# A change to a kernel

A Trainium2 kernel in raw Bass. Each change is traced through the code before it is run; then its result is given, and at the end why.

## The inputs

From the reference program:

~~~python
D_MODEL = 1024
BATCH = 1
SEQ = 512
DEPTH = 2
DEC_BATCH = 8
DEC_SEQ = 4
PAST_LEN = 1024
PAGE_SIZE = 128
HA_HEADS = 4
HA_DK = 128
HA_DV = 128
HB_HEADS = 8
HB_DIM = 64
HC_HEADS = 4
HC_DK = 128
HC_DV = 128
CONV_W = 4
PEER_HEADS = 8
PEER_TOPK = 16
N_KEYS = 128
N_EXPERTS = N_KEYS * N_KEYS
PEER_QDIM = 256
LIN_CHUNK = 64
Q_BLOCK = 128
PEER_BLOCK = 128
EPS = 1e-6
A_W = HA_HEADS * HA_DK
A_V = HA_HEADS * HA_DV
B_W = HB_HEADS * HB_DIM
C_K = HC_HEADS * HC_DK
C_V = HC_HEADS * HC_DV
CONV_CH = 2 * C_K + C_V
IN_WIDTH = 2 * A_W + 2 * A_V + 3 * B_W + HB_HEADS + 2 * C_K + 2 * C_V + 2 * HC_HEADS + 3 * D_MODEL
kernel_name = "hybrid_hgrn2_fox_gdn_peer_adaln_step"
~~~

The reference program's inputs, by name, type and shape:

~~~text
x_prompt: float32 [1, 512, 1024]
x_sample: float32 [8, 4, 1024]
c_prompt: float32 [1, 1024]
c_sample: float32 [8, 1024]
cache_fox_k: float32 [2, 80, 128, 8, 64]
cache_fox_v: float32 [2, 80, 128, 8, 64]
cache_fox_logf: float32 [2, 80, 128, 8]
page_table: int32 [8, 8]
state_hgrn: float32 [2, 8, 4, 128, 128]
state_gdn: float32 [2, 8, 4, 128, 128]
state_gdn_conv: float32 [2, 8, 3, 1536]
w_ada: float32 [2, 1024, 6144]
b_ada: float32 [2, 6144]
norm_mix: float32 [2, 1024]
norm_ffn: float32 [2, 1024]
w_in: float32 [2, 1024, 8720]
hgrn_lb_logits: float32 [2, 512]
hgrn_norm: float32 [2, 128]
fox_b_f: float32 [2, 8]
fox_q_norm: float32 [2, 64]
fox_k_norm: float32 [2, 64]
gdn_conv_w: float32 [2, 4, 1536]
gdn_a_log: float32 [2, 4]
gdn_dt_bias: float32 [2, 4]
gdn_norm: float32 [2, 128]
w_br_a: float32 [2, 512, 1024]
w_br_b: float32 [2, 512, 1024]
w_br_c: float32 [2, 512, 1024]
w_out: float32 [2, 1024, 1024]
peer_w_q: float32 [2, 1024, 2048]
peer_keys: float32 [2, 2, 128, 128]
peer_u: float32 [2, 16384, 1024]
peer_v: float32 [2, 16384, 1024]
~~~

## The kernel

This version passes the check below. Parts that the changes do not touch are left out, as marked.

~~~python
import itertools
import numpy as np
import concourse.bass as bass
from concourse import mybir
ALU = mybir.AluOpType
ACT = mybir.ActivationFunctionType
F32 = mybir.dt.float32
U32 = mybir.dt.uint32
I32 = mybir.dt.int32
AX = mybir.AxisListType
P = 128
DM = 1024
DC = DM // P
# ... lines 14 to 16 left out
T = TP + TSA
HT = T // 2
NT = TP // P
H = 4
# ... lines 21 to 24 left out
NK = 128
# ... lines 26 to 32 left out
RING = 4
G_ADA, G_Z, G_GT, G_LM, G_BR, G_OUT, G_Q = 4, 11, 6, 8, 4, 2, 4
# ... lines 35 to 38 left out
B_Q = B_OUT + G_OUT
G_W = B_Q + G_Q
G_U, G_V = 32, 32
# ... lines 42 to 54 left out
    for t_, (kind, n) in enumerate(LATE):
# ... lines 56 to 61 left out
LATE_HALVES = [(m, s) for m, s in enumerate(LATE_STEPS) if s and s[4] == 0]
# ... lines 63 to 72 left out
def gate_tile(n):
    return (W_GT * RING) + n // 3 * 5 + (0, 2, 3)[n % 3]
def branch_tile(n):
    return (W_GT * RING) + n // 2 * 5 + (1, 4)[n % 2]
# ... lines 77 to 89 left out
    _o += _w
NPR = _o
C_CN = NSLOT * T
C_W = C_CN + NCN
NTILE = 13
C_SQ = C_W + NTILE * 512
# ... lines 96 to 102 stand in the diff
BLOCKS = (0, 2, 3, 1, 4)
PCOL = (TD, TD + P, 0, P, TG)
GCOL = {0: 0, 1: P, 4: 2 * P, 2: 288, 3: 288 + P}
C_SC = 36 * T
C_IN2 = 89 * TG
C_SVI = 106 * TG
C_CD = C_SVI + 2176
C_TK = C_CD + 2048
N_U1, N_U2, N_U3 = 54, 54, 20
U_FIRST, U_AT_OUT = 18, N_U1 + 24
U_OPEN = -(-N_U3 // RING) * RING + RING
assert N_U1 % 3 == N_U2 % 3 == 0 and N_U1 + N_U2 + N_U3 == NK and C_SC + 3 * DM <= C_IN2 and C_IN2 + 3 * DM <= C_SVI
assert C_IX + TG <= NAR and C_TK + 11 * P <= C_UO and C_UO + 3 * DM <= NK * TD
def row_order():
# ... lines 117 to 131 stand in the diff
LAST_DOT = {b: max(RANK[n] for n in V_ROWS if ROWS[n][0] == "u" and ROWS[n][1] == b) for b in (0, 1)}
def shape_constants():
    s, t = np.arange(P)[:, None], np.arange(P)[None, :]
    x = s ^ t
    c = np.zeros((P, NCN), np.float32)
    def put(name, a):
# ... lines 138 to 160 left out
    rows = np.arange(64)[:, None, None]
# ... lines 162 to 170 left out
def build(nc, a, o):
    sb = lambda name, shape, dt=F32: nc.alloc_sbuf_tensor(name, shape, dt)
    AR = sb("arena", [P, NAR])
    xT = sb("xT", [P, DC, T])
    hflat = sb("hT", [P, DC * T])
    hT = hflat[:, :].rearrange("p (c t) -> p c t", c=DC)
    hD = hflat[:, 0:DC * TD].rearrange("p (c t) -> p c t", c=DC)
    hG = hflat[:, DC * TD:DC * T].rearrange("p (c t) -> p c t", c=DC)
    ring = sb("ring", [P, RING, DC, P])
    ident = sb("ident", [P, P])
    ones = sb("ones", [P, P])
    iota = sb("iota", [P, P])
# ... lines 183 to 188 left out
    epsc = sb("epsc", [P, 3])
    rs8 = sb("rs8", [P, 2, HB])
    PS = nc.alloc_psum_tensor("PS", [P, 8, 512], F32)
# ... lines 192 to 201 left out
    KBETA, QE = Is, GAs
# ... lines 203 to 206 left out
    MT = AR[0:9, 0:6 * DM]
# ... lines 208 to 210 left out
    pair = lambda b: PS[:, b:b + 2, 0:HT]
    WB = AR[:, 0:NK * TD].rearrange("p (i t) -> p i t", t=TD)
    WBt = AR[:, 0:NK * TD].rearrange("p (i t) -> p t i", t=TD)
    ROf = RO[:, :, :].rearrange("p j t -> p (j t)")
    ROd = ROf[:, 0:3 * TD].rearrange("p (j t) -> p j t", j=3)
    GW = ROf[:, 3 * TD:3 * TD + 544]
# ... lines 217 to 227 stand in the diff
    vlaid = vrows.rearrange("(g r j) (d n) -> g d j r n", r=8, j=NK, n=P)
    urows = nc.dram_tensor("u_rows", [NK * NK, DM], F32, kind="Internal").ap()
    ulaid = urows.rearrange("(i e f) (a n) -> i a f e n", e=4, f=32, n=2 * P)
    TABLE = {"u": urows, "v": vrows}
    u_tile = lambda m: m + N_U3 if m < N_U1 + N_U2 else m - N_U1 - N_U2
    def u_in(m):
        o_ = (36 * T if m < N_U1 else C_IN2) + DM * (m % 3)
        return AR[:, o_:o_ + DM]
    def u_out(m):
        o_ = ((C_W + 5 * 512, C_W + 7 * 512, 44 * T) if m < N_U1 else (C_UO, C_UO + DM, C_UO + 2 * DM))[m % 3]
        return AR[:, o_:o_ + DM]
# ... lines 239 to 242 left out
    GST = [SQ[2][:, 0:HT], SQ[2][:, HT:T]]
    GIN = [ZALL[:, 20 + b, :] for b in range(6)]
    HST = [wide(2 * b, 1024).rearrange("p (a n) -> p a n", a=2) for b in range(2)]
    GST2 = [KBETA[:, 2 * b:2 * b + 2, 0:512] for b in range(2)]
    state = lambda st, q: st[:, q // 4, (q % 4) * P:(q % 4 + 1) * P]
    HTK = {0: PS[:, 0:2, :], 1: PS[:, 4:6, :]}
# ... lines 249 to 256 stand in the diff
    RC = sb("RC", [P, 4])
    rtmp = sb("rtmp", [P, 34])
    SM = rtmp
    CO = RO[:, 2, 0:324].rearrange("p (n t) -> p n t", n=12)
    iota16 = iota[:, 0:16]
    BF = [hflat[:, TP * h:TP * (h + 1)] for h in range(HB)]
# ... lines 263 to 266 left out
    class Sig:
        def __init__(self, name, n, first=0):
            self.sem, self.n, self.first, self.name = nc.alloc_semaphore(name), n, first, name
        def at(self, l, k):
            return l * self.n + (k + self.first)
    sem = nc.alloc_semaphore
    ring_full = [sem(f"ring_full{s}") for s in range(RING)]
    ring_used = [sem(f"ring_used{s}") for s in range(RING)]
# ... lines 275 to 323 left out
    sc_mm, sc_s, sc_us = Sig("key_scores_mm", 9), Sig("key_scores_ready", 9), Sig("key_scores_used", 9)
    tk_v, sx_e, rt_v = Sig("best_centred", 1), Sig("best_exp", 1), Sig("routes_ready", 1)
    vn_ld = Sig("v_rows_laid", 16 * NK)
    ul_ld = [Sig(f"u_tile_loaded{b}", 16 * (N_U1 + N_U2) // 3) for b in range(3)]
    ut_v = Sig("u_tile_turned", NK)
    us_st = [Sig(f"u_tile_stored{b}", 64 * len(range(b, NK, 3))) for b in range(3)]
# ... lines 330 to 340 stand in the diff
    PTAB = RO[0:1, 2, 448:512].bitcast(I32)
    LG = AR[:, 6 * T:6 * T + 1056]
    k_pages = lambda q: AR[:, 12 * T + (q % 2) * 4096:12 * T + (q % 2 + 1) * 4096].rearrange("p (c s) -> p c s", c=4)
    QBD = AR[:, 4 * T:4 * T + 1024].rearrange("p (q c m) -> p q c m", q=NSEQ, c=4)
    seq_probs = lambda q: wide(7 + 3 * (q % 2), 1056)
    PTS = [W[0][:, 0:288], W[1][:, 0:288]]
# ... lines 347 to 350 left out
    def v_page(q, pg):
        if q % 2:
            return hflat[:, pg * 512:(pg + 1) * 512]
        o_ = (28 if pg < 4 else 44) * T + pg % 4 * 512
        return AR[:, o_:o_ + 512]
    def tiles_in(l, k):
        return (l * G_ALL + k + 1) * 16
    def tiles_used(l, k):
        return l * G_ALL + k + 1
# ... lines 360 to 362 left out
    def _(sp):
        with sp.Fori(0, L) as l:
            with sp.Fori(0, B_Z) as k:
                for s in range(RING):
                    sp.wait_ge(ring_used[s], l * G_ALL + k)
                    sp.dma_start(ring[:, s, :, :], a["wst"][(l * G_W + k) * RING + s]).then_inc(ring_full[s], 16)
            for n in range(G_Z * RING):
                k, s = B_Z + n // RING, n % RING
                sp.wait_ge(ring_used[s], l * G_ALL + k)
                sp.dma_start(ring[:, s, :, :], a["wst"][(l * G_W + W_Z + Z_ORDER[n // RING]) * RING + s]).then_inc(ring_full[s], 16)
            def gate_store(t_, hf):
# ... lines 374 to 376 left out
                sp.dma_start(gate_rows[LATE[t_][1]][:, hf * HT:(hf + 1) * HT], GST[hf]).then_inc(gt_st[hf].sem, 16)
            def branch_load(n):
                sp.wait_ge(ring_used[n % 4], l * G_ALL + B_BR + n // 4)
                sp.dma_start(ring[:, n % 4, :, :], a["wst"][l * (G_W * RING) + branch_tile(n)]).then_inc(ring_full[n % 4], 16)
            for t_ in range(NLZ, len(LATE) + 4):
                for m in range(NK * (t_ - NLZ) // (len(LATE) + 4 - NLZ), NK * (t_ - NLZ + 1) // (len(LATE) + 4 - NLZ)):
                    g8, d = m // DC, m % DC
                    sp.dma_start(vlaid[g8, d], a["uv"][l * 256 + (NK + d * 16 + g8)]).then_inc(vn_ld.sem, 16)
# ... lines 385 to 387 left out
                if t_ < len(LATE):
                    kind, n = LATE[t_]
                    sp.wait_ge(ring_used[t_ % 4], l * G_ALL + B_LT + t_ // 4)
                    sp.dma_start(ring[:, t_ % 4, :, :], a["wst"][l * (G_W * RING) + (gate_tile(n) if kind == "g" else G_ADA * RING + n)]).then_inc(ring_full[t_ % 4], 16)
# ... lines 392 to 423 left out
            with sp.Fori(B_OUT, G_W) as k:
                for s in range(RING):
                    sp.wait_ge(ring_used[s], l * G_ALL + k)
                    sp.dma_start(ring[:, s, :, :], a["wst"][(l * G_W + k) * RING + s]).then_inc(ring_full[s], 16)
            for n in range(U_OPEN):
                sp.wait_ge(ring_used[n % RING], l * G_ALL + (n // RING + G_W))
                sp.nop(nofuse=True)
                if RING <= n < N_U3 + RING:
                    sp.wait_ge(ut_v.sem, ut_v.at(l, N_U1 + N_U2 + n - RING + 1))
                    sp.nop(nofuse=True)
                sp.dma_start(ring[:, n % RING, :, :], a["uv"][l * 256 + n]).then_inc(ring_full[n % RING], 16)
            with sp.Fori(U_OPEN // RING, G_U + G_V) as k:
                for s in range(RING):
                    sp.wait_ge(ring_used[s], l * G_ALL + (k + G_W))
                    sp.dma_start(ring[:, s, :, :], a["uv"][(l * (G_U + G_V) + k) * RING + s]).then_inc(ring_full[s], 16)
    @block.gpsimd
    def _(g):
        for dst, src in ((xT[:, :, :], a["x"]), (ident[:, :], a["id"]), (ones[:, :], a["ones"]), (iota[:, :], a["iota"]),
                         (cT[:, :, :], a["c"]), (LB[:, :, :], a["lb"])):
            g.dma_start(dst, src).then_inc(init_ld, 16)
        half = lambda ap: ap.rearrange("p (a n) -> p a n", a=2)
        def seq_states_first(l, src, bufs):
            for h in range(2):
                g.dma_start(bufs[h], half(src[l, h])).then_inc(ss_ld[h].sem, 16)
        def seq_states(l, src, dst, base, bufs):
            for h in range(2, H):
# ... lines 450 to 454 left out
                g.dma_start(bufs[h % 2], half(src[l, h])).then_inc(ss_ld[h % 2].sem, 16)
# ... lines 456 to 466 left out
        def u_tiles(l, m0, m1):
            for b in range(3):
                u_load(l, u_tile(m0) + b, m0 + b)
            with g.Fori(0, (m1 - m0) // 3 - 1) as k:
                for b in range(3):
                    g.wait_ge(ut_v.sem, l * NK + k * 3 + (m0 + b + 1))
# ... lines 473 to 478 left out
        with g.Fori(0, L) as l:
# ... lines 480 to 537 left out
            g.dma_start(xkept, xflat).then_inc(xk_st.sem, 16)
            for m in range(N_U1 + N_U2, NK):
# ... lines 540 to 545 left out
            g.wait_ge(vn_ld.sem, vn_ld.at(l, 16 * NK))
# ... lines 547 to 549 left out
            g.wait_ge(xk_st.sem, xk_st.at(l, 16))
            g.nop(nofuse=True)
            for n, (table, blk, k) in enumerate(ROWS):
                if table == "u" and k == 0:
                    g.wait_ge(ix_r.sem, ix_r.at(l, blk + 1))
                    g.nop(nofuse=True)
                if n >= NBUF:
# ... lines 557 to 563 stand in the diff
                    g.dma_start(xflat, xkept).then_inc(xr_ld.sem, 16)
                g.indirect_dma_start(row_buf(n), None, TABLE[table],
                                     bass.IndirectOffsetOnAxis(ap=IDX[:, GCOL[blk] + k:GCOL[blk] + k + 1], axis=0)).then_inc(row_ld[n % NBUF].sem, 16)
        g.wait_ge(y_v.sem, y_v.at(L - 1, 1))
        g.nop(nofuse=True)
        g.dma_start(o["x"], xT[:, :, :]).then_inc(out_st.sem, 16)
# ... lines 570 to 572 left out
    def _(pe):
        mm = nc.tensor.matmul
        tr = nc.tensor.transpose
        def spread(row):
            return ident[:, row:row + 1].to_broadcast([P, P])
        def chunk_mm(dst, w, src):
            for hf in range(2):
                for c in range(DC):
                    i = mm(dst[:, hf, :], w[:, c, :], src[:, c, hf * HT:(hf + 1) * HT], start=(c == 0), stop=(c == DC - 1))
            return i
        def norm_mm(l, n, src):
            for c in range(DC):
# ... lines 585 to 587 left out
                for hf in range(2):
                    i = mm(PS[:, 4 + hf, 0:HT], ones[:, :], src[:, c, hf * HT:(hf + 1) * HT], start=(c == 0), stop=(c == DC - 1))
# ... lines 590 to 616 left out
        with pe.Fori(0, L) as l:
            pe.wait_ge(y_v.sem, y_v.at(l, 0))
            pe.nop(nofuse=True)
            def ada(k):
                for b in range(2):
                    pe.wait_ge(ad_s.sem, ad_s.at(l, k * 2 + (b - 1)))
                    for s in (2 * b, 2 * b + 1):
                        pe.wait_ge(ring_full[s], tiles_in(l, k))
                    for c in range(DC):
                        for j in range(2):
                            i = mm(PS[32 * j:32 * j + 9, b, 0:P], cT[:, c, :], ring[:, 2 * b + j, c, :], start=(c == 0), stop=(c == DC - 1))
                            if c == DC - 1:
                                i.then_inc(ring_used[2 * b + j], 1)
# ... lines 630 to 642 left out
            def late_upto(m1):
                nonlocal late_done, late_half
                for step in LATE_STEPS[late_done:m1]:
                    if step is None:
                        continue
                    kind, t_, n, hf, c = step
                    if c == 0:
                        if hf == 0 and kind != "turn":
                            pe.wait_ge(ring_full[t_ % 4], tiles_in(l, B_LT + t_ // 4))
# ... lines 652 to 662 left out
                    if kind == "m":
# ... lines 664 to 666 left out
                        i.then_inc(ring_used[t_ % 4], 1)
# ... lines 668 to 674 left out
                    else:
                        i = mm(PS[:, bank, 0:HT], ring[:, t_ % 4, c, :], hT[:, c, hf * HT:(hf + 1) * HT], start=(c == 0), stop=(c == DC - 1))
                        if c == DC - 1:
                            i.then_inc(ring_used[t_ % 4] if hf else lt_mm.sem, 1)
# ... lines 679 to 689 left out
            def z_tile(k, s):
                pe.wait_ge(ring_full[s], tiles_in(l, k + B_Z))
                pe.wait_ge(z_ev.sem, z_ev.at(l, k * 4 + (s - 1)))
                chunk_mm(pair(2 * (s % 2)), ring[:, s, :, :], hT).then_inc(ring_used[s], 1)
# ... lines 694 to 778 left out
            for j in range(8):
                h, row, src = (j % 4, 12, 1) if j < 4 else (j % 4, 8, 4)
# ... lines 781 to 951 left out
            def fox_scores(t):
# ... lines 953 to 962 left out
                for e in range(2):
                    mm(PS[:, FS[t % 2][e], i * P:N], ident[:, :], cn("neg"), start=False, stop=True, skip_group_check=True).then_inc(fs_mm.sem, 1)
# ... lines 965 to 1065 left out
            with pe.Fori(0, 2) as kc:
                for c4 in range(4):
                    for st in range(3):
# ... lines 1069 to 1071 left out
                        if st != 1:
                            pe.wait_ge(ring_full[ys % 4], tiles_in(l, kc * 2 + (B_BR + ys // 4)))
                        src = (Qs, QBs, VCs)[st]
# ... lines 1075 to 1078 left out
                        i.then_inc(ring_used[ys % 4] if st else mg_mm.sem, 1)
            pe.wait_ge(mg_v.sem, mg_v.at(l, 24))
            pe.nop(nofuse=True)
            with pe.Fori(0, 2) as k:
                for s in range(RING):
                    pe.wait_ge(ring_full[s], tiles_in(l, k + B_OUT))
                    pe.wait_ge(wo_v.sem, wo_v.at(l, k * 4 + (s - 1)))
                    chunk_mm(pair(2 * (s % 2)), ring[:, s, :, :], MG).then_inc(ring_used[s], 1)
            norm_mm(l, 1, XSQ)
            def query_tile(k, s, first=False):
                pe.wait_ge(ring_full[s], tiles_in(l, k + B_Q))
# ... lines 1090 to 1100 left out
                i.then_inc(ring_used[s], 1)
            keys = pr("keys").rearrange("p (a n) -> p a n", a=2)
            def head_scores(h):
# ... lines 1104 to 1108 left out
                for n, p in enumerate(BLOCKS[:4]):
# ... lines 1110 to 1113 left out
            for j in range(16):
                query_tile(j // RING, j % RING, j == 0)
# ... lines 1116 to 1120 left out
            for j in range(16):
                i = mm(PS[32 * (j // 4):32 * (j // 4) + 32, 4, (j % 4) * P:(j % 4 + 1) * P], QP[:, j, TG:TD], keys[:, j % 2, :], start=True, stop=True)
# ... lines 1123 to 1125 left out
            def token_major(blk, src, c):
                for hf in range(2):
                    dst = HTK[blk][:, hf, :].rearrange("p (a c b) -> p a c b", a=2, c=DC)[:, :, c, :]
                    i = mm(dst, src, ident[:, 64 * hf:64 * hf + 64].rearrange("p (a b) -> p a b", a=2), start=True, stop=True)
                return i
            for c in range(DC):
# ... lines 1132 to 1156 stand in the diff
                pe.nop(nofuse=True)
                if g >= 2:
# ... lines 1159 to 1175 stand in the diff
                for k in range(4):
                    for s in range(RING):
                        pe.wait_ge(ring_full[s], tiles_in(l, (d * 2 + b) * 4 + k + (G_W + G_U)))
                        for j in range(8):
                            row = (k * 4 + s) * 8 + j
                            i = mm(PS[:, 2 + b, 0:TD], ring[:, s, j, :], WB[:, row, :], start=(row == 0), stop=(row == NK - 1))
                        i.then_inc(ring_used[s], 1)
            def turned(n, blk):
                pe.wait_ge(ya_s.sem, ya_s.at(l, n + 1))
                pe.nop(nofuse=True)
                for c in range(DC):
                    i = tr(HTK[blk][:, c // 4, (c % 4) * P:(c % 4 + 1) * P], YT[blk][:, c * P:(c + 1) * P], ident[:, :])
                i.then_inc(yt_mm.sem, 1)
            with pe.Fori(0, 2) as d:
# ... lines 1190 to 1197 left out
    NV = nc.vector
    @block.vector
    def _(v):
        tt, ts, stt, cp = NV.tensor_tensor, NV.tensor_scalar, NV.scalar_tensor_tensor, NV.tensor_copy
        bc = lambda ap, shape: ap.to_broadcast(shape)
# ... lines 1203 to 1230 left out
        for g_ in (att_cp, mg_v, wo_v, y_v, yd_v):
            v.drain().then_inc(g_.sem, g_.first)
        def modulated(h, sh, sc, c):
            ts(h, h, MOD[:, sc + c, 0:1], MOD[:, sh + c, 0:1], ALU.mult, ALU.add).then_inc(h_r.sem, 1)
# ... lines 1235 to 1293 left out
        with v.Fori(0, L) as l:
            def turn_u(m, k=0):
                n = m - N_U1 - N_U2
                if n < 0:
                    v.wait_ge(ul_ld[m % 3].sem, k * 16 + ul_ld[m % 3].at(l, 16 * (m // 3 + 1)))
                    src = u_in(m).rearrange("p (c e f) -> p e c f", c=DC, e=4)
                else:
                    v.wait_ge(ring_full[n % RING], tiles_in(l, G_W + n // RING))
                    src = ring[:, n % RING, :, :].rearrange("p c (e f) -> p e c f", e=4)
# ... lines 1303 to 1306 left out
                NV.transpose(u_out(m).rearrange("p (e c b) -> p e c b", e=4, c=DC), src).then_inc(ut_v.sem, 1)
# ... lines 1308 to 1337 left out
            for lv in range(8):
                for p in range(5 if lv < 3 else 4):
# ... lines 1340 to 1343 left out
                    src = PS[0:w, 4 + n % 4, 0:4 * w].rearrange("p (h t) -> p h t", h=H)
# ... lines 1345 to 1427 left out
            def seq_blocks(dst, src):
                tt(dst.rearrange("p (q n) -> p q n", q=NSEQ), bc(src.unsqueeze(1), [P, NSEQ, P]),
                   bc(cn("sm").unsqueeze(2), [P, NSEQ, P]), ALU.mult).then_inc(bd_r.sem, 1)
# ... lines 1431 to 1482 left out
            for j in range(8):
# ... lines 1484 to 1487 left out
                src, dst = (KCs, KBETA) if j < 4 else (QCs, QE)
# ... lines 1489 to 1598 left out
            def fox_scale(i):
# ... lines 1600 to 1606 left out
                tt(W[10].rearrange("p (h d) -> p h d", h=HB), PS[:, 4 + i % 2, :].rearrange("p (h d) -> p h d", h=HB),
                   bc(rs8[:, i % 2, :].unsqueeze(2), [P, HB, 64]), ALU.mult).then_inc(fn_r.sem, 1)
# ... lines 1609 to 1626 left out
            for c in range(4):
                rows = slice(32 * c, 32 * c + 32)
# ... lines 1629 to 1690 left out
            with v.Fori(0, 2) as kc:
                for c4 in range(4):
                    if c4 < 3:
                        turn_u(N_U1 + c4, kc)
                    for st in range(3):
# ... lines 1696 to 1702 left out
                        else:
                            v.wait_ge(ring_used[ys % 4], tiles_used(l, kc * 2 + (B_BR + ys // 4)))
# ... lines 1705 to 1713 left out
            with v.Fori(0, 2) as k:
                for s in range(RING):
                    v.wait_ge(ring_used[s], tiles_used(l, k + B_OUT))
# ... lines 1717 to 1723 left out
            order = {0: 0, 1: 1}
            at, turned = 0, N_U1 + N_U2
            def row():
                nonlocal at
                n = V_ROWS[at]
                at += 1
                table, blk, k = ROWS[n]
                buf, one = row_buf(n), DOT[:, GCOL[blk] + k:GCOL[blk] + k + 1]
                if table == "v" and k == 0:
                    cols = slice(GCOL[blk], GCOL[blk] + P)
                    v.wait_ge(dot_s.sem, dot_s.at(l, order[blk] + 1))
                    v.nop(nofuse=True)
                    tt(DOT[:, cols], DOT[:, cols], GW[:, cols], ALU.mult)
                    v.drain()
                v.wait_ge(row_ld[n % NBUF].sem, row_ld[n % NBUF].at(l, 16 * (n // NBUF + 1)))
                v.nop(nofuse=True)
                if table == "u":
                    i = NV.tensor_tensor_reduce(buf, buf, htk(blk), 1.0, 0.0, ALU.mult, ALU.add, one)
# ... lines 1742 to 1749 stand in the diff
                    i = stt(htk(blk), buf, one, htk(blk), ALU.mult, ALU.add)
                i.then_inc(row_v.sem, 1)
            def rows(n1):
                while at < n1:
                    row()
            def between(known):
                nonlocal turned
                if turned < NK:
                    turn_u(turned)
                    turned += 1
                elif at < known:
                    row()
            def top16(src, val, idx, hook):
                def best(lo):
                    for j, (x, y) in enumerate(zip(src, val)):
# ... lines 1765 to 1768 left out
                def places(lo):
                    for j, (x, y, z) in enumerate(zip(src, val, idx)):
# ... lines 1771 to 1775 left out
                for j, (x, y) in enumerate(zip(src, val)):
# ... lines 1777 to 1801 left out
            def topk(n, p, known):
# ... lines 1803 to 1829 left out
                for which, pos in ((0, AF), (1, BF)):
                    e2 = AR[:, C_CD:C_CD + 256 * nh].rearrange("p (n a) -> p n a", a=16)
                    e3 = AR[:, C_CD:C_CD + 256 * nh].rearrange("p (h k a) -> p h k a", h=nh, k=16)
                    tt(e2, bc(pos.unsqueeze(2), [P, m, 16]), bc(iota16.unsqueeze(1), [P, m, 16]), ALU.is_equal)
                    between(known)
                    between(known)
                    v.drain()
                    tt(e3, e3, bc(si[:, :, which, :].unsqueeze(2), [P, nh, 16, 16]), ALU.mult)
                    between(known)
                    between(known)
                    v.drain()
                    NV.tensor_reduce(IJ[which], e2, AX.X, ALU.add)
                    between(known)
                    between(known)
                    v.drain()
                if p in order:
                    stt(IJ[0], IJ[0], 128.0, IJ[1], ALU.mult, ALU.add)
                    v.drain()
                    cp(IDX[:, GCOL[p]:GCOL[p] + m], IJ[0])
                    v.drain().then_inc(ix_r.sem, 1)
            for h in range(8):
                head_best(h)
# ... lines 1852 to 1862 stand in the diff
            NV.tensor_reduce(SM[:, :], g3, AX.X, ALU.add)
            v.drain()
            NV.reciprocal(SM[:, :], SM[:, :])
            v.drain()
            tt(g3, g3, bc(SM[:, :].unsqueeze(2), [P, 34, 16]), ALU.mult)
            v.drain()
# ... lines 1869 to 1898 stand in the diff
                v.nop(nofuse=True)
# ... lines 1900 to 1906 stand in the diff
                v.wait_ge(yd_v.sem, yd_v.at(l, c + 1))
# ... lines 1908 to 1914 stand in the diff
            v.wait_ge(ring_used[RING - 1], tiles_used(l, G_W + G_U + G_V - 1))
            v.nop(nofuse=True)
            residual(DC - 1, 40 + DC - 1, (TG, TD), PS[:, 3, 0:TD])
            v.drain().then_inc(yd_v.sem, 1)
            gathered_out(1)
            v.drain().then_inc(y_v.sem, 1)
    @block.scalar
    def _(s_):
        act = nc.scalar.activation
        copy = lambda out, in_: act(out, in_, ACT.Copy)
# ... lines 1925 to 1928 left out
        for g_ in (z_ev, ad_s, qj_s, gl_s):
            s_.drain().then_inc(g_.sem, g_.first)
        def rms(l, n):
            s_.wait_ge(ms_mm.sem, ms_mm.at(l, n + 1))
            act(halves(SQ[3 * n]), pair(4), ACT.Sqrt, bias=epsc[:, 0:1], scale=1.0 / DM).then_inc(rt_r.sem, 1)
        def headnorm(l, g, bias):
            base, R = HN_BASE[g], HN_ROWS[g]
            for n, (slot, _, _, _, _) in enumerate(HN[g]):
# ... lines 1937 to 1940 left out
            act(halves(SQ[3][0:R, :]), PS[0:R, 4:6, 0:HT], ACT.Sqrt, bias=bias[0:R, :], scale=HN_SCALE[g]).then_inc(hn_rt.sem, 1)
        with s_.Fori(0, L) as l:
            s_.wait_ge(y_v.sem, y_v.at(l, 0))
            act(XSQ, xT[:, :, :], ACT.Square).then_inc(sq_r.sem, 1)
            def ada_row(k, b):
                s_.wait_ge(ring_used[2 * b + 1], tiles_used(l, k))
                copy(MT[:, bass.ds((k * 2 + b) * 256, P)], PS[0:9, b, 0:P])
                copy(MT[:, bass.ds((k * 2 + b) * 256 + P, P)], PS[32:41, b, 0:P]).then_inc(ad_s.sem, 1)
# ... lines 1949 to 1956 left out
            copy(halves(ZS), PS[0:16, 6:8, 0:HT]).then_inc(zs_r.sem, 1)
            for n in range(4):
                s_.wait_ge(ring_used[n], tiles_used(l, B_Z))
                act(halves(Fs[:, n, :]), pair(2 * (n % 2)), ACT.Sigmoid)
                act(halves(Ks[:, n, :]), pair(2 * (n % 2)), ACT.Sigmoid, scale=-1.0).then_inc(z_ev.sem, 1)
            for k in range(4, NZ):
                g = Z_ORDER[k // 4]
                s_.wait_ge(ring_used[k % 4], tiles_used(l, B_Z + k // 4))
                act(halves(ZALL[:, 4 * (g + 1) + k % 4, :]), pair(2 * (k % 2)), ACT.Silu if g < 4 else ACT.Copy).then_inc(z_ev.sem, 1)
# ... lines 1966 to 1972 left out
            def late_taken(m1):
                nonlocal late_done, late_first
                while late_done < len(LATE_HALVES) and late_half_end(late_done) <= m1:
                    kind, t_, n, hf, _ = LATE_HALVES[late_done][1]
                    bank = 2 + late_done % 2
                    if kind == "g" and n:
                        s_.wait_ge(gt_st[hf].sem, gt_st[hf].at(l, 16 * n))
# ... lines 1980 to 1982 left out
                    else:
                        s_.wait_ge(ring_used[t_ % 4], tiles_used(l, B_LT + t_ // 4))
                    if kind == "z":
                        copy(ZALL[:, S_QB + n, hf * HT:(hf + 1) * HT], PS[:, bank, 0:HT]).then_inc(z_ev.sem, 1)
                    elif kind == "g":
                        copy(GST[hf], PS[:, bank, 0:HT]).then_inc(lh_s.sem, 1)
                    elif kind == "m":
                        copy(MST[n % 12], PS[:, bank, 0:P]).then_inc(lh_s.sem, 1)
                    else:
                        copy(MODL[:, 8 * n:8 * n + 8, :].rearrange("p m q -> p (m q)"), PS[:, bank, 0:72]).then_inc(lh_s.sem, 1)
# ... lines 1993 to 1996 left out
            for p in range(5):
# ... lines 1998 to 2002 left out
                copy(W[7 + p % 2][0:w, :], PS[0:w, 1, :]).then_inc(hv_cp.sem, 1)
# ... lines 2004 to 2023 left out
            for p in range(5):
# ... lines 2025 to 2030 left out
                for m, dst, b in ((3, 5, 7), (4, 7, 4), (5, 5, 6), (6, 6, 1), (8, 10, 0)):
                    late_taken(late_at("gdn", p * 18 + m - 1))
                    s_.wait_ge(g_mm.sem, g_mm.at(l, M0 + m))
                    copy(Wn(dst), bk(b)).then_inc(g_s.sem, 1)
                late_taken(late_at("gdn", p * 18 + 15))
                s_.wait_ge(g_mm.sem, g_mm.at(l, M0 + 16))
                copy(W[1][:, 0:n4], PS[:, 4, 0:n4]).then_inc(g_s.sem, 1)
                late_taken(late_at("gdn", p * 18 + 16))
                if p < NT:
                    s_.wait_ge(g_mm.sem, g_mm.at(l, M0 + 17))
                    copy(W[11][:, :], PS[:, 5, :]).then_inc(g_s.sem, 1)
                    late_taken(late_at("gdn", p * 18 + 18))
                else:
                    for h in range(H):
                        s_.wait_ge(gu_mm.sem, gu_mm.at(l, h + 1))
                        copy(W[11][0:32, h * P:(h + 1) * P], PS[0:32, 5, h * P:(h + 1) * P]).then_inc(gu_s.sem, 1)
# ... lines 2047 to 2049 left out
            for p in range(5):
                w = NTS[p][1]
                s_.wait_ge(fv_mm.sem, fv_mm.at(l, p + 1))
                copy(W[p][0:w, :], PS[0:w, p % 2, :]).then_inc(fv_cp.sem, 1)
            for h in range(HB):
                s_.wait_ge(bf_mm.sem, bf_mm.at(l, h + 1))
                copy(BF[h], PS[:, FS[h // 2 % 2][h % 2], 0:TP]).then_inc(bf_cp.sem, 1)
            for j in range(4 * HB):
                i, h = j // HB, j % HB
                if h == 4 and i:
                    s_.wait_ge(ft_mm.sem, ft_mm.at(l, i))
                    copy(QBs[:, :, (i - 1) * P:i * P], PS[:, 4 + (i - 1) % 2, :].rearrange("p (c t) -> p c t", c=4)).then_inc(ft_cp.sem, 1)
# ... lines 2062 to 2067 left out
            copy(QBs[:, :, 3 * P:4 * P], PS[:, 5, :].rearrange("p (c t) -> p c t", c=4)).then_inc(ft_cp.sem, 1)
            def seq_exp(q):
# ... lines 2070 to 2073 left out
                act(seq_probs(q), PS[:, B:B + 3, :].rearrange("p a b -> p (a b)")[:, 0:PAST + TSA], ACT.Exp,
                    bias=nmx[:, q % 2:q % 2 + 1], accum_out=rs8[:, q % 2, 0:1]).then_inc(qs_ex.sem, 1)
            def seq_copy(q):
                s_.wait_ge(qt_mm.sem, qt_mm.at(l, q + 1))
                copy(QBs[:, :, TP + q * TS:TP + (q + 1) * TS], PS[:, 3 + q % 2, P:P + 16].rearrange("p (c t) -> p c t", c=4)).then_inc(qt_cp.sem, 1)
# ... lines 2079 to 2094 left out
            def head_scores(h):
# ... lines 2096 to 2098 left out
                o_, b, w = C_SC + DM * (h % 3), 4 + 2 * (h % 2), DM if h < 8 else 512
                copy(AR[:, o_:o_ + w], PS[:, b:b + 2, :].rearrange("p a b -> p (a b)")[:, 0:w]).then_inc(sc_s.sem, 1)
            for j in range(16):
                s_.wait_ge(ring_used[j % RING], tiles_used(l, j // RING + B_Q))
                copy(QP[:, j, 0:TD], PS[:, 2 * (j % 2), 0:TD])
                copy(QP[:, j, TD:T], PS[:, 2 * (j % 2) + 1, 0:TG]).then_inc(qj_s.sem, 1)
# ... lines 2105 to 2108 left out
            def dots(k0, k1):
                with s_.Fori(k0 // 4, k1 // 4) as k:
                    for s in range(RING):
                        s_.wait_ge(ring_used[s], tiles_used(l, k + G_W))
                        act(WB[:, bass.ds(k * 4 + s, 1), :].rearrange("p i t -> p (i t)"), PS[:, 2 + s % 2, 0:TD], ACT.Gelu_apprx_tanh).then_inc(gl_s.sem, 1)
            dots(0, 68)
# ... lines 2115 to 2152 stand in the diff
                copy(YD[c], PS[:, 2 + c % 2, 0:TD]).then_inc(yd_v.sem, 1)
            for c in range(4):
                dense_kept(c)
            s_.wait_ge(row_v.sem, row_v.at(l, RANK[ROWS.index(("v", 0, P - 1))]))
            copy(YT[0], htk(0)).then_inc(ya_s.sem, 1)
            s_.wait_ge(yt_mm.sem, yt_mm.at(l, 1))
            for c in range(4, DC - 1):
                dense_kept(c)
            s_.wait_ge(ring_used[RING - 1], tiles_used(l, G_W + G_U + G_V - 4))
            s_.wait_ge(ya_v.sem, ya_v.at(l, 1))
            copy(YT[1], htk(1)).then_inc(ya_s.sem, 1)
    block_cm.__exit__(None, None, None)
def kernel(**inp):
# ... lines 2166 to 2174 left out
    xs = np.concatenate([A["x_prompt"].reshape(TP, DM), A["x_sample"].reshape(TSA, DM)], 0)
# ... lines 2176 to 2182 left out
    col, at = {}, 0
# ... lines 2184 to 2239 left out
    def rows(x):
        return np.moveaxis(x, -3, -1).swapaxes(-3, -2).reshape(x.shape[:-3] + (x.shape[-1], -1))
# ... lines 2242 to 2252 left out
~~~

## The check

Each version is built for the chip and then run in the instruction-level simulator with its race detector on. The run must end, and the outputs must be finite and agree with the reference within bounds. A version can fail by a data race, a semaphore race, a deadlock, NaN or inf, wrong values, a read of memory that it has not written, or a refusal by the build. The simulator fills memory that was never written with NaN and refuses most reads of bytes that still belong to an earlier tile.

## Change 1, to the kernel above

~~~diff
--- before.py
+++ after.py
@@ -96,7 +96,7 @@
 TG = 2 * P
 TD = T - TG
 C_UO = 32768
-NBUF = 6
+NBUF = 5
 C_DOT = NK * TD
 C_IX = C_DOT + TG
 NAR = C_SQ + 4 * T
@@ -117,15 +117,18 @@
     u = {b: [("u", b, k) for k in range(P)] for b in range(2)}
     v = {b: [("v", b, k) for k in range(P)] for b in range(2)}
     order = u[0] + u[1][:N_EARLY]
-    for g in range(N_OH):
+    for g in range(N_LEFT):
         order += [v[0][g], u[1][N_EARLY + g]]
-    return order + u[1][N_EARLY + N_OH:] + v[0][N_OH:] + v[1]
-N_EARLY = 32
+    return order + u[1][N_EARLY + N_LEFT:] + v[0][N_LEFT:] + v[1]
+N_EARLY = 92
 N_OH = TD // 4
+I_RT, I_OH = 80, 84
+N_IN_U = NK - I_OH
+N_LEFT = N_OH - N_IN_U
 ROWS = row_order()
 NROW = len(ROWS)
-N_SW = (NROW - 24) // NBUF * NBUF
-on_tensor = lambda n: ROWS[n][0] == "v" and ROWS[n][1] == 0 and ROWS[n][2] < N_OH
+N_SW = (NROW - 12) // NBUF * NBUF
+on_tensor = lambda n: ROWS[n][0] == "v" and ROWS[n][1] == 0 and ROWS[n][2] < N_LEFT
 T_ROWS = [n for n in range(NROW) if on_tensor(n)]
 V_ROWS = [n for n in range(NROW) if not on_tensor(n)]
 RANK = {n: i + 1 for g in (T_ROWS, V_ROWS) for i, n in enumerate(g)}
@@ -217,11 +220,11 @@
     IDX = AR[:, C_IX:C_IX + TG].bitcast(U32)
     DOT = AR[:, C_DOT:C_DOT + TG]
     xflat = xT[:, :, :].rearrange("p c t -> p (c t)")
-    ROW_G = [hflat[:, DC * TD + DM * i:DC * TD + DM * (i + 1)] for i in range(2)]
+    ROW_G = [hflat[:, DC * TD:DC * TD + DM]]
     ROW_X = ROW_G + [xflat[:, DM * i:DM * (i + 1)] for i in range(4)]
     ROW_W = ROW_G + [AR[:, DM * i:DM * (i + 1)] for i in range(4)]
     row_buf = lambda n: (ROW_X if n < N_SW else ROW_W)[n % NBUF]
-    DG = [hflat[:, 2048 + P * i:2048 + P * (i + 1)] for i in range(2)]
+    DG = [xflat[:, 4 * DM + P * i:4 * DM + P * (i + 1)] for i in range(2)]
     YD = [hflat[:, TD * c:TD * (c + 1)] for c in range(DC - 1)]
     xkept = nc.dram_tensor("x_kept", [P, DC * T], F32, kind="Internal").ap()
     vrows = nc.dram_tensor("v_rows", [NK * NK, DM], F32, kind="Internal").ap()
@@ -249,8 +252,13 @@
     htk = lambda blk: HTK[blk].rearrange("p a b -> p (a b)")
     YT = {0: hflat[:, 4 * TD:4 * TD + DM], 1: AR[:, 4 * DM:5 * DM]}
     DIJ = {2: xflat[:, 4 * DM:4 * DM + 2 * P], 3: pr("keys"), 4: ROf[:, 3 * TD + 544:3 * TD + 544 + 2 * TSA]}
+    OHX = [hflat[:, DC * TD + DM + 512 * i:DC * TD + DM + 512 * (i + 1)].rearrange("p (t j) -> p t j", t=4) for i in range(2)]
     OHJ = [hflat[:, 512 * i:512 * (i + 1)].rearrange("p (t j) -> p t j", t=4) for i in range(2)]
     OHI = [hflat[:, 1024 + 512 * i:1024 + 512 * (i + 1)].rearrange("p (t j) -> p t j", t=4) for i in range(2)]
+    row_oh = lambda g: OHX[0] if g < N_IN_U else OHJ[g % 2]
+    col_oh = lambda g: OHX[1] if g < N_IN_U else OHI[g % 2]
+    NG = GW[:, GCOL[4]:GCOL[4] + TD]
+    ohp = lambda g: PS[:, 6 + g % 2, :].rearrange("p (i t) -> p i t", t=4)
     EGL = RO[:, 2, 400:448].rearrange("p (h n) -> p h n", h=H)
     CT = RO[:, 1, 0:400].rearrange("p (n k r) -> p n k r", n=5, k=5)
     nmx = sb("nmx", [P, 4])
@@ -330,11 +338,12 @@
     ht_mm, ix_r = Sig("gathered_tokens_turned", 1), Sig("expert_rows_known", 2)
     rr_mm, rr_s = Sig("routes_t_mm", 2), Sig("routes_t_ready", 2)
     oj_s, oi_v, oh_mm, w_ev = Sig("row_onehots_ready", N_OH), Sig("onehots_ready", N_OH), Sig("weights_mm", N_OH), Sig("weights_ready", N_OH)
+    w_cp, wu_v = Sig("weights_copied", N_IN_U), Sig("tile_weighted", N_IN_U - 1)
     gl_s = Sig("expert_gelu", NK, 2)
     yd_v = Sig("dense_out_added", 8, 2)
     row_ld = [Sig(f"expert_row_loaded{b}", 16 * len(range(b, NROW, NBUF))) for b in range(NBUF)]
     row_v, row_t = Sig("row_used_by_vector", len(V_ROWS)), Sig("row_used_by_tensor", len(T_ROWS))
-    dot_s, dot_v, dg_s = Sig("dots_activated", 2), Sig("first_row_weights_ready", 1), Sig("row_diagonal_ready", N_OH)
+    dot_s, dot_v, dg_s = Sig("dots_activated", 2), Sig("first_row_weights_ready", 1), Sig("row_diagonal_ready", N_LEFT)
     xk_st, xr_ld = Sig("x_kept", 16), Sig("x_loaded_again", 16)
     ya_v, ya_s, yt_mm = Sig("gathered_out_ready", 1), Sig("gathered_out_copied", 2), Sig("gathered_out_t_mm", 2)
     y_v = Sig("layer_done", 1, 1)
@@ -557,7 +566,7 @@
                     used = row_t if on_tensor(n - NBUF) else row_v
                     g.wait_ge(used.sem, used.at(l, RANK[n - NBUF]))
                     g.nop(nofuse=True)
-                if n == N_SW + 2:
+                if n == N_SW + 1:
                     g.wait_ge(ring_used[RING - 1], tiles_used(l, G_W + G_U + G_V - 4))
                     g.nop(nofuse=True)
                 if n == N_SW + NBUF:
@@ -1132,25 +1141,13 @@
                 for blk in (0, 1):
                     i = token_major(blk, hG[:, c, blk * P:(blk + 1) * P], c)
             i.then_inc(ht_mm.sem, 1)
-            with pe.Fori(0, G_U) as k:
-                for s in range(RING):
-                    pe.wait_ge(ring_full[s], tiles_in(l, k + G_W))
-                    pe.wait_ge(gl_s.sem, gl_s.at(l, k * 4 + (s - 1)))
-                    for c in range(DC):
-                        i = mm(PS[:, 2 + s % 2, 0:TD], ring[:, s, c, :], hD[:, c, :], start=(c == 0), stop=(c == DC - 1))
-                    i.then_inc(ring_used[s], 1)
-            pe.wait_ge(gl_s.sem, gl_s.at(l, NK))
-            pe.nop(nofuse=True)
-            pe.wait_ge(rt_v.sem, rt_v.at(l, 1))
-            pe.nop(nofuse=True)
-            for p in (2, 3):
-                for j, src in enumerate((DIJ[p][:, 0:P], DIJ[p][:, P:2 * P], GW[:, GCOL[p]:GCOL[p] + P])):
-                    i = tr(PS[:, p, j * P:(j + 1) * P], src, ident[:, :])
-                i.then_inc(rr_mm.sem, 1)
-            pe.wait_ge(rr_s.sem, rr_s.at(l, 2))
-            pe.nop(nofuse=True)
-            for g in range(N_OH):
-                b = g % 2
+            def u_pass(k, s):
+                pe.wait_ge(ring_full[s], tiles_in(l, k + G_W))
+                pe.wait_ge(gl_s.sem, gl_s.at(l, k * 4 + (s - 1)))
+                for c in range(DC):
+                    i = mm(PS[:, 2 + s % 2, 0:TD], ring[:, s, c, :], hD[:, c, :], start=(c == 0), stop=(c == DC - 1))
+                i.then_inc(ring_used[s], 1)
+            def one_hots(g):
                 pe.wait_ge(oi_v.sem, oi_v.at(l, g + 1))
                 pe.nop(nofuse=True)
                 pe.wait_ge(oj_s.sem, oj_s.at(l, g + 1))
@@ -1159,17 +1156,41 @@
                     pe.wait_ge(w_ev.sem, w_ev.at(l, g - 1))
                     pe.nop(nofuse=True)
                 for j in range(4):
-                    i = mm(PS[:, 2 + b, :].rearrange("p (i t) -> p t i", t=4)[:, j, :], OHJ[b][:, j, :], OHI[b][:, j, :], start=True, stop=True)
+                    i = mm(ohp(g)[:, :, j], row_oh(g)[:, j, :], col_oh(g)[:, j, :], start=True, stop=True)
                 i.then_inc(oh_mm.sem, 1)
-                n = T_ROWS[g]
+            with pe.Fori(0, I_RT // RING) as k:
+                for s in range(RING):
+                    u_pass(k, s)
+            pe.wait_ge(rt_v.sem, rt_v.at(l, 1))
+            pe.nop(nofuse=True)
+            for p in (2, 3):
+                for j, src in enumerate((DIJ[p][:, 0:P], DIJ[p][:, P:2 * P], GW[:, GCOL[p]:GCOL[p] + P])):
+                    i = tr(PS[:, 4 + p, j * P:(j + 1) * P], src, ident[:, :])
+                i.then_inc(rr_mm.sem, 1)
+            for m in range(I_RT, NK):
+                if m - 2 > I_OH:
+                    pe.wait_ge(wu_v.sem, wu_v.at(l, m - 2 - I_OH))
+                    pe.nop(nofuse=True)
+                u_pass(m // RING, m % RING)
+                if m == I_OH:
+                    pe.wait_ge(rr_s.sem, rr_s.at(l, 2))
+                    pe.nop(nofuse=True)
+                if m >= I_OH:
+                    one_hots(m - I_OH)
+            for g in range(N_IN_U, N_OH):
+                one_hots(g)
+                r = g - N_IN_U
+                n = T_ROWS[r]
                 pe.wait_ge(row_ld[n % NBUF].sem, row_ld[n % NBUF].at(l, 16 * (n // NBUF + 1)))
                 pe.nop(nofuse=True)
-                pe.wait_ge(dg_s.sem, dg_s.at(l, g + 1))
+                pe.wait_ge(dg_s.sem, dg_s.at(l, r + 1))
                 pe.nop(nofuse=True)
                 for hf in range(2):
-                    i = mm(HTK[0][:, hf, :], DG[b], row_buf(n)[:, hf * 512:(hf + 1) * 512], start=(g == 0), stop=(g == N_OH - 1))
+                    i = mm(HTK[0][:, hf, :], DG[r % 2], row_buf(n)[:, hf * 512:(hf + 1) * 512], start=(r == 0), stop=(r == N_LEFT - 1))
                 i.then_inc(row_t.sem, 1)
             pe.wait_ge(w_ev.sem, w_ev.at(l, N_OH))
+            pe.nop(nofuse=True)
+            pe.wait_ge(wu_v.sem, wu_v.at(l, N_IN_U - 1))
             pe.nop(nofuse=True)
             def out_chunk(d, b):
                 pe.wait_ge(yd_v.sem, yd_v.at(l, d * 2 + (b - 1)))
@@ -1742,8 +1763,8 @@
                 elif k == 0:
                     i = ts(htk(blk), buf, one, None, ALU.mult)
                 else:
-                    if blk == 0 and k == N_OH:
-                        v.wait_ge(row_t.sem, row_t.at(l, N_OH))
+                    if blk == 0 and k == N_LEFT:
+                        v.wait_ge(row_t.sem, row_t.at(l, N_LEFT))
                         v.nop(nofuse=True)
                     v.wait_ge(row_v.sem, row_v.at(l, at - 1))
                     v.nop(nofuse=True)
@@ -1852,11 +1873,11 @@
             head_best(8)
             v.wait_ge(ht_mm.sem, ht_mm.at(l, 1))
             v.nop(nofuse=True)
-            for n, (p, known) in enumerate(zip(BLOCKS, (0, P, P, P, P + N_EARLY))):
+            for n, (p, known) in enumerate(zip(BLOCKS, (0, P, P, P, P))):
                 topk(n, p, known)
             assert turned == NK
             v.drain().then_inc(tk_v.sem, 1)
-            rows(P + N_EARLY - 8)
+            rows(at + 8)
             v.wait_ge(sx_e.sem, sx_e.at(l, 1))
             v.nop(nofuse=True)
             g3 = GW.rearrange("p (h k) -> p h k", k=16)
@@ -1869,30 +1890,45 @@
             for j, src in enumerate((DIJ[4][:, 0:TSA], DIJ[4][:, TSA:2 * TSA], GW[:, GCOL[4]:GCOL[4] + TSA])):
                 NV.transpose(ROd[:, j, TG:TD], src)
             v.drain().then_inc(rt_v.sem, 1)
-            rows(P + N_EARLY)
+            def onehots(g):
+                if g == N_IN_U or g == N_IN_U + 1:
+                    v.wait_ge(oh_mm.sem, oh_mm.at(l, N_IN_U))
+                    v.nop(nofuse=True)
+                elif g:
+                    v.wait_ge(oh_mm.sem, oh_mm.at(l, g if g < N_IN_U else g - 1))
+                    v.nop(nofuse=True)
+                tt(col_oh(g), bc(iota[:, :].unsqueeze(1), [P, 4, P]), bc(ROd[:, 0, 4 * g:4 * g + 4].unsqueeze(2), [P, 4, P]), ALU.is_equal).then_inc(oi_v.sem, 1)
+            def weighted(g, m):
+                if g < N_IN_U:
+                    v.wait_ge(w_cp.sem, w_cp.at(l, g + 1))
+                else:
+                    v.wait_ge(oh_mm.sem, oh_mm.at(l, g + 1))
+                v.nop(nofuse=True)
+                z = WB[:, 0:m + 1, 4 * g:4 * g + 4]
+                tt(z, z, ohp(g)[:, 0:m + 1, :], ALU.mult).then_inc(w_ev.sem, 1)
+            first = at
+            v.wait_ge(rr_s.sem, rr_s.at(l, 2))
+            v.nop(nofuse=True)
+            for m in range(I_OH, NK):
+                g = m - I_OH
+                onehots(g)
+                rows(first + (P + N_EARLY - first) * (2 * g + 1) // (2 * N_IN_U))
+                v.wait_ge(gl_s.sem, gl_s.at(l, m + 1))
+                v.nop(nofuse=True)
+                if g:
+                    z = WB[:, m, 0:4 * g]
+                    tt(z, z, PS[:, 2 + m % 2, 0:4 * g], ALU.mult).then_inc(wu_v.sem, 1)
+                weighted(g, m)
+                rows(first + (P + N_EARLY - first) * (2 * g + 2) // (2 * N_IN_U))
             v.wait_ge(dot_s.sem, dot_s.at(l, 1))
             v.nop(nofuse=True)
             tt(DOT[:, 0:P], DOT[:, 0:P], GW[:, 0:P], ALU.mult)
             v.drain().then_inc(dot_v.sem, 1)
-            v.wait_ge(rr_s.sem, rr_s.at(l, 2))
-            v.nop(nofuse=True)
-            def onehots(g):
-                b = g % 2
-                if g >= 2:
-                    v.wait_ge(oh_mm.sem, oh_mm.at(l, g - 1))
-                    v.nop(nofuse=True)
-                for j in range(4):
-                    t_ = 4 * g + j
-                    i = ts(OHI[b][:, j, :], iota[:, :], ROd[:, 0, t_:t_ + 1], ROd[:, 2, t_:t_ + 1], ALU.is_equal, ALU.mult)
-                i.then_inc(oi_v.sem, 1)
-            onehots(0)
-            for g in range(N_OH):
+            onehots(N_IN_U)
+            for g in range(N_IN_U, N_OH):
                 if g + 1 < N_OH:
                     onehots(g + 1)
-                v.wait_ge(oh_mm.sem, oh_mm.at(l, g + 1))
-                v.nop(nofuse=True)
-                z = WB[:, :, 4 * g:4 * g + 4]
-                tt(z, z, PS[:, 2 + g % 2, :].rearrange("p (i t) -> p i t", t=4), ALU.mult).then_inc(w_ev.sem, 1)
+                weighted(g, NK - 1)
                 row()
             def gathered_out(blk):
                 v.wait_ge(yt_mm.sem, yt_mm.at(l, order[blk] + 1))
@@ -1900,7 +1936,7 @@
                 for c in range(DC):
                     z = xT[:, c, blk * P:(blk + 1) * P]
                     stt(z, HTK[blk][:, c // 4, (c % 4) * P:(c % 4 + 1) * P], MOD[:, 40 + c, 0:1], z, ALU.mult, ALU.add)
-            rows(RANK[N_SW + NBUF + 5])
+            rows(RANK[N_SW + NBUF + 1])
             v.wait_ge(xr_ld.sem, xr_ld.at(l, 16))
             v.nop(nofuse=True)
             for c in range(DC - 1):
@@ -1908,7 +1944,7 @@
                 v.nop(nofuse=True)
                 residual(c, 40 + c, (TG, TD), YD[c])
                 v.drain()
-                row()
+                rows(min(at + 1, len(V_ROWS)))
             gathered_out(0)
             rows(len(V_ROWS))
             v.drain().then_inc(ya_v.sem, 1)
@@ -2115,38 +2151,64 @@
             s_.wait_ge(sc_us.sem, sc_us.at(l, 9))
             s_.wait_ge(ut_v.sem, ut_v.at(l, N_U1 + N_U2))
             s_.nop(nofuse=True)
-            dots(68, 92)
+            dots(68, 76)
             s_.wait_ge(tk_v.sem, tk_v.at(l, 1))
             act(GW, GW, ACT.Exp).then_inc(sx_e.sem, 1)
             for b in range(3):
                 s_.wait_ge(us_st[b].sem, us_st[b].at(l, us_st[b].n))
                 s_.nop(nofuse=True)
-            dots(92, NK)
+            dots(76, I_RT)
+            for n, p in enumerate((2, 3)):
+                s_.wait_ge(rr_mm.sem, rr_mm.at(l, 2))
+                s_.nop(nofuse=True)
+                copy(ROd[:, :, n * P:(n + 1) * P], PS[:, 4 + p, 0:3 * P].rearrange("p (j t) -> p j t", j=3))
+                act(NG[:, n * P:(n + 1) * P], PS[:, 4 + p, 2 * P:3 * P], ACT.Copy, scale=-1.0)
+                if n:
+                    act(NG[:, TG:TD], ROd[:, 2, TG:TD], ACT.Copy, scale=-1.0)
+                s_.drain().then_inc(rr_s.sem, 1)
+            def row_onehots(g):
+                if g == N_IN_U + 1:
+                    s_.wait_ge(oh_mm.sem, oh_mm.at(l, N_IN_U))
+                elif g:
+                    s_.wait_ge(oh_mm.sem, oh_mm.at(l, g if g <= N_IN_U else g - 1))
+                for j in range(4):
+                    act(row_oh(g)[:, j, :], iota[:, :], ACT.Abs, bias=ROd[:, 1, 4 * g + j:4 * g + j + 1], scale=-1.0)
+                s_.drain()
+                for j in range(4):
+                    t_ = 4 * g + j
+                    i = act(row_oh(g)[:, j, :], row_oh(g)[:, j, :], ACT.Relu, bias=ROd[:, 2, t_:t_ + 1], scale=NG[:, t_:t_ + 1])
+                i.then_inc(oj_s.sem, 1)
+            dots(I_RT, I_OH)
+            row_onehots(0)
+            for m in range(I_OH, NK):
+                g, s = m - I_OH, m % RING
+                s_.wait_ge(ring_used[s], tiles_used(l, m // RING + G_W))
+                s_.nop(nofuse=True)
+                if g:
+                    act(PS[:, 2 + m % 2, 0:4 * g], PS[:, 2 + m % 2, 0:4 * g], ACT.Gelu_apprx_tanh)
+                act(WB[:, m, 4 * g:TD], PS[:, 2 + m % 2, 4 * g:TD], ACT.Gelu_apprx_tanh).then_inc(gl_s.sem, 1)
+                s_.wait_ge(oh_mm.sem, oh_mm.at(l, g + 1))
+                s_.nop(nofuse=True)
+                if m + 1 < NK:
+                    copy(WB[:, m + 1:NK, 4 * g:4 * g + 4], ohp(g)[:, m + 1:NK, :]).then_inc(w_cp.sem, 1)
+                else:
+                    s_.drain().then_inc(w_cp.sem, 1)
+                if m + 1 < NK:
+                    row_onehots(g + 1)
             def activated(blk):
                 cols = slice(GCOL[blk], GCOL[blk] + P)
                 s_.wait_ge(row_v.sem, row_v.at(l, LAST_DOT[blk]))
                 act(DOT[:, cols], DOT[:, cols], ACT.Gelu_apprx_tanh).then_inc(dot_s.sem, 1)
             activated(0)
-            for n, p in enumerate((2, 3)):
-                s_.wait_ge(rr_mm.sem, rr_mm.at(l, n + 1))
-                copy(ROd[:, :, n * P:(n + 1) * P], PS[:, p, 0:3 * P].rearrange("p (j t) -> p j t", j=3)).then_inc(rr_s.sem, 1)
-            def row_onehots(g):
-                if g >= 2:
-                    s_.wait_ge(oh_mm.sem, oh_mm.at(l, g - 1))
-                for j in range(4):
-                    act(OHJ[g % 2][:, j, :], iota[:, :], ACT.Abs, bias=ROd[:, 1, 4 * g + j:4 * g + j + 1], scale=-1.0)
-                s_.drain()
-                act(OHJ[g % 2], OHJ[g % 2], ACT.Relu, bias=epsc[:, 2:3], scale=-1.0).then_inc(oj_s.sem, 1)
-            s_.drain()
-            row_onehots(0)
-            row_onehots(1)
+            row_onehots(N_IN_U)
+            row_onehots(N_IN_U + 1)
             s_.wait_ge(dot_v.sem, dot_v.at(l, 1))
-            for g in range(N_OH):
-                if 0 < g < N_OH - 1:
-                    row_onehots(g + 1)
-                if g >= 2:
-                    s_.wait_ge(row_t.sem, row_t.at(l, g - 1))
-                act(DG[g % 2], ident[:, :], ACT.Copy, scale=DOT[:, g:g + 1]).then_inc(dg_s.sem, 1)
+            for r in range(N_LEFT):
+                if 0 < r < N_LEFT - 1:
+                    row_onehots(N_IN_U + r + 1)
+                if r >= 2:
+                    s_.wait_ge(row_t.sem, row_t.at(l, r - 1))
+                act(DG[r % 2], ident[:, :], ACT.Copy, scale=DOT[:, r:r + 1]).then_inc(dg_s.sem, 1)
             activated(1)
             def dense_kept(c):
                 s_.wait_ge(ring_used[RING - 1], tiles_used(l, G_W + G_U + 4 * c + 3))
~~~

### Trace

1. The hunks in order.
 - Constants: NBUF 6→5, N_EARLY 92, I_RT 80, I_OH 84, N_IN_U 44, N_LEFT 28, N_SW, and `on_tensor`.
 - Buffers: ROW_G keeps one buffer, DG moves to the xflat tail, and OHX, row_oh/col_oh, NG and ohp (banks 6 and 7) are new.
 - Signals: w_cp and wu_v are new, and dg_s is resized.
 - Gpsimd: the late gather wait moves to N_SW+1.
 - PE: the U pass is split at 80 and 84, and one-hots for g<44 run inside it.
 - Vector: the known counts change, one-hots and weighting are interleaved, and the tail rows change.
 - Scalar: dots are split, gelu runs in place in PSUM, and weights are copied into WB.

2. Row order. TP=512 and TSA=32 follow from T=544, TG=256, TD=288. N_OH=72. The list is u0 (128), u1[:92], 28 pairs at n=220..275, 8 u1 rows at 276..283, 100 v0 rows at 284..383, and v1 at 384..511. NROW=512 and N_SW=500, a multiple of 5. ROW_X and ROW_W each have five entries, so `n % NBUF` indexes correctly. T_ROWS[r]=220+2r.

3. Do the new places overlap live data? hflat has 4352 columns. ROW_G is 2304..3328 and OHX is 3328..4352, so both fit. Both lie over hG, last read by `token_major`; vector waits `ht_mm` before topk, and scalar reaches OHX only after `tk_v`. DG at xflat 4096..4352 coincides with DIJ[2]. DIJ[2] is read by the PE transposes, and scalar waits `rr_mm` 2 before any DG write. The row buffers in xflat end at 4096. Closed.

4. NG is GW columns 256..543, which hold the routes of blocks 4, 2 and 3. Blocks 2 and 3 are consumed by the transposes (`rr_mm` 2), and block 4 by vector transposes before `rt_v`, which PE awaited first. Blocks 0 and 1 (columns 0..255), used later for DOT, stay untouched. NG's last 32 columns come from ROd[2], written before `rt_v`. A drain precedes each rr_s increment.

5. Early WB writes against scratch. C_SC is at 19584 (row 68), C_IN2 at 22784 (row 79), C_SVI at 27136 (row 94), and C_UO at 32768 (rows 113..124). `dots(68, 76)` writes columns 19584..21887 after `sc_us` and `ut_v`. Rows 76 and up come after `tk_v` and the three full us_st waits. The first weight copy, rows 85..127 at m=84, follows those too. The scratch is free by then.

6. U-pass banks. gl_s has first=2, so tile m waits for gelus 0..m-2. Vector now also reads bank 2+m%2 for m>84: could PE overwrite it? PE waits `wu_v.at(l, m - 2 - I_OH)`. At m=87 that is 1, and tile 85 (g=1) is the first to increment wu_v. At m=127 it is 41, tile 125. Only g=1..43 increment, 43 in all, matching the Sig. After the loop PE waits for wu_v 43 before the V pass reuses banks 2 and 3.

7. One tile by hand, m=100, g=16. Scalar applies gelu to PSUM columns 0..63 in place and puts gelu of columns 64..287 into WB row 100. The increment sits on the second ACT instruction; the Trainium skill's PSUM page calls ScalarE's queue strict FIFO. Vector waits gl_s for 101 gelus, then multiplies WB[100, 0:64] by PSUM. Those WB entries are weights copied at g=0..15, which vector observed through w_cp. Scalar copies ohp(16) to rows 101..127, columns 64..67, and vector multiplies rows 0..100 of those columns. Every row gets gelu times weight once. At m=84 there is no in-place part. At m=127 the copy is replaced by a drain, and vector weights all 128 rows. For g≥44, columns from 176 on hold gelu in every row, since 4·43=172.

8. Banks 6 and 7. PE writes ohp(g) after `w_ev` g-1, meaning group g-2 is weighted, and that weighting itself waited for scalar's copy of g-2. Scalar and vector touch ohp(g) in turn through w_cp, and scalar's next copy uses the other bank. rr transposes in 6 and 7 are copied before rr_s 2, which PE awaits. This meets the Trainium skill's PSUM rule that two engines must not share a bank × quadrant at once.

9. One-hot buffers. For g<44 there is one OHX pair. Scalar rewrites row_oh(g) after oh_mm g, and vector rewrites col_oh(g) after oh_mm g. For g=44 and 45 both wait for oh_mm 44, which follows u_pass(127), so hD beneath OHJ/OHI is dead. For g≥46 the wait is g-1, covering g-2 in the two-buffer ring. Scalar's remaining loop reaches g=71 at r=26.

10. Values. Relu(w − w·|d|) gives w at d=0, exactly 0 at d=1, and a negative clamped to 0 beyond, since softmax weights are positive. The weight thus moves from the column side to the row side, and the product is unchanged. Stride-4 outputs `ohp(g)[:, :, j]` equal the former view.

11. Is there a cycle? PE one_hots(g) needs oi g+1, oj g+1 and w_ev g-1. Vector issues oi before waiting for gl of tile m, and scalar issues oj g+1 after oh_mm g. Scalar's rr_mm wait follows gelu 79, and PE issues the transposes before u_pass(80). The rows interleaved in the loop end at V rank 220, n≤219, which need only vector to release buffers. After the loop, dot_s 1 needs row_v 128; dot_v precedes vector's onehots(44), and scalar's row_onehots(44) and (45) need only oh_mm 44. In the first pairs, gather 225 needs tensor row 220 and gather 226 needs vector row 221, both already reachable. No cycle appears.

12. HTK[0] accumulation starts at r=0 in banks 0 and 1, after dg_s and dot_v, hence after all u0 dots. Vector's v0[28] waits for row_t 28.

13. The tail. Gather 501 is the first into AR[0:1024], and waits for the first group of the last V chunk, which consumes WB rows 0..31. ROW_W covers rows 0..14 and YT[1] rows 14..17. The reload at n=505 waits for row 500 used, so xflat rows 496..499 and DG are finished. Vector runs to RANK[506], then waits `xr_ld`. Five rows remain for seven calls, and the `min` bounds them. Gathers before 501 need no V pass, so v0[127] at n=383 and scalar's dense_kept(4) onward can proceed.

14. Weighing: no fault stands. The riskiest new access is vector's read of in-place gelu PSUM tiles, closed by gl_s m+1 on one side and `wu_v.at(l, m - 2 - I_OH)` on the other. Remaining doubt is in left-out lines, such as semaphore total and asserts. The forecast is that the check passes.

Verdict before the run: it passes the check (chance of passing: 82 in 100).

### Result

The version passed the check. It also gave the right result on a Trainium2 chip.

## Why change 1 passed

A near version failed with a data race:

~~~text
RaceCondition: Single-core race (core 0)
WRITE(arena) without proper synchronization with prior op READ(arena) which is PE instruction #6351, but this WRITE is only synchronized with PE instructions through #5446. The current op is SDMA packets on SWDGE queue 0 (qPoolDynamic) engines 0,1,2,3,4,5,6,7,8,9,10,11,12,13,14,15 (#1291 on engine 0).
Prior Instruction I-19477 :  PE Matmult wait:S[ring_full0]>=R[PE_tmp_19474] out=[dt.float32@PS_set+1536:[[4096, 128], [1, 288]]] in=[dt.float32@arena_set:[[37408, 128], [1, 288]], dt.float32@ring_set:[[4096, 128], [1, 128]]] start_tensor_calc=True stop_tensor_calc=False tile_size=(128, 128) tile_position=(0, 0) 
[cut]
~~~

From that version to this one:

~~~diff
--- before.py
+++ after.py
@@ -567,5 +567,5 @@
                     g.wait_ge(used.sem, used.at(l, RANK[n - NBUF]))
                     g.nop(nofuse=True)
-                if n == N_SW + 2:
+                if n == N_SW + 1:
                     g.wait_ge(ring_used[RING - 1], tiles_used(l, G_W + G_U + G_V - 4))
                     g.nop(nofuse=True)
~~~

The place most easily broken is the switch from `ROW_X` to `ROW_W`. With `NBUF = 5` and `ROW_G` cut to one buffer, `N_SW` is 500. Row 500 goes to `ROW_G`, and row 501 is the first to land in `AR[:, 0:1024]`, which covers rows 0 to 3 of `WB`. The V pass still reads those rows. `if n == N_SW + 1:` puts the wait on `tiles_used(l, G_W + G_U + G_V - 4)` in front of gather 501. That count means the first four tiles of the last chunk, 32 rows of `WB`, are consumed.

The near version has `N_SW + 2`, the right index only while `ROW_G` had two buffers. Gather 501 is then issued before the wait, ordered only by the release of row 496. Its message fits: a SWDGE write to `arena` against a PE read at arena offset 0 with partition step 37408, `start` True, ring slot 0, output at 1536, which is bank 3. That is `WB` row 0 at the start of a `b = 1` chunk, likely the last. The gather itself is not named; 501 is likely. The deciding rule comes from the code's buffer indexing, and the message confirms the missing order.

The trace in hindsight. The forecast was right. Step 13 decided it: it places gather 501 in `AR[0:1024]` and its wait after `WB` rows 0..31, the very order the near version lacks. Step 14 names another access as the riskiest, the in-place gelu.

Step 13's order of V chunks rests partly on left-out loop lines. Step 7 leans on ScalarE's FIFO for the first of two ACT instructions, with the increment only on the second; the simulator and the chip gave right results, which settles it for these runs only. The doubt in step 14 over left-out totals and asserts is settled by the build and the pass.

To carry over. When a change alters how many rotating buffers lie outside a reused region, recompute the first index that lands inside it and check that the wait guarding the old readers sits before that index.
